# A change to a kernel

A Trainium2 kernel in Tile for eight cores. Each change is traced through the code before it is run; then its result is given, and at the end why.

## The inputs

From the reference program:

~~~python
D_MODEL = 1024
BATCH = 1
SEQ = 512
DEPTH = 1
MEM_LEN = 256
MOBA_HEADS = 8
MOBA_HEAD_DIM = 64
MOBA_BLOCK = 256
MOBA_TOPK = 3
FOX_HEADS = 8
FOX_HEAD_DIM = 64
MEM_HEADS = 4
MEM_HEAD_DIM = 128
Q_BLOCK = 128
ROPE_THETA = 500000.0
ROPE_FRACTION_DIV = 4
N_BRANCHES = 3
D_FF = ((-((-8 * D_MODEL) // 3)) + 255) // 256 * 256
NORM_EPS = 1e-6
MOBA_WIDTH = MOBA_HEADS * MOBA_HEAD_DIM
FOX_WIDTH = FOX_HEADS * FOX_HEAD_DIM
MEM_WIDTH = MEM_HEADS * MEM_HEAD_DIM
IN_SIZES = (MOBA_WIDTH,) * 3 + (FOX_WIDTH,) * 3 + (FOX_HEADS, MEM_WIDTH) + (D_MODEL,) * N_BRANCHES
D_IN = sum(IN_SIZES)
kernel_name = "hybrid_moba_fox_memory_layer"
_drawn_inputs = setup_float32
def setup_float32(seed: int = 0) -> dict:
    key = jax.random.key(0)
    ks = jax.random.split(key, 24)
    L = DEPTH
    def normal(k, shape, scale):
        return jax.random.normal(k, shape, jnp.float32) * scale
    def gain(k, shape):
        return 1.0 + 0.1 * jax.random.normal(k, shape, jnp.float32)
    return {
        "x": normal(ks[0], (BATCH, SEQ, D_MODEL), 1.0),
        "mem": normal(ks[1], (BATCH, MEM_LEN, D_MODEL), 1.0),
        "g_mix": gain(ks[2], (L, D_MODEL)),
        "w_in": normal(ks[3], (L, D_MODEL, D_IN), D_MODEL ** -0.5),
        "b_forget": 4.0 + 0.5 * jax.random.normal(ks[4], (L, FOX_HEADS), jnp.float32),
        "g_q_moba": gain(ks[5], (L, MOBA_HEAD_DIM)),
        "g_k_moba": gain(ks[6], (L, MOBA_HEAD_DIM)),
        "g_q_fox": gain(ks[7], (L, FOX_HEAD_DIM)),
        "g_k_fox": gain(ks[8], (L, FOX_HEAD_DIM)),
        "g_q_mem": gain(ks[9], (L, MEM_HEAD_DIM)),
        "g_k_mem": gain(ks[10], (L, MEM_HEAD_DIM)),
        "g_mem": gain(ks[11], (L, D_MODEL)),
        "w_mem_kv": normal(ks[12], (L, D_MODEL, 2 * MEM_WIDTH), D_MODEL ** -0.5),
        "w_br_moba": normal(ks[13], (L, MOBA_WIDTH, D_MODEL), MOBA_WIDTH ** -0.5),
        "w_br_fox": normal(ks[14], (L, FOX_WIDTH, D_MODEL), FOX_WIDTH ** -0.5),
        "w_br_mem": normal(ks[15], (L, MEM_WIDTH, D_MODEL), MEM_WIDTH ** -0.5),
        "w_out": normal(ks[16], (L, D_MODEL, D_MODEL), D_MODEL ** -0.5),
        "g_ffn": gain(ks[17], (L, D_MODEL)),
        "w_gate": normal(ks[18], (L, D_MODEL, D_FF), D_MODEL ** -0.5),
        "w_up": normal(ks[19], (L, D_MODEL, D_FF), D_MODEL ** -0.5),
        "w_down": normal(ks[20], (L, D_FF, D_MODEL), D_FF ** -0.5),
    }
def setup_float32(seed=0):
    import zlib
    import numpy as np
    out = dict(_drawn_inputs(seed))
    spreads = {}
    factors = {'g_q_moba': 5.983,
     'g_k_moba': 5.891,
     'g_q_fox': 4.584,
     'g_k_fox': 4.977,
     'g_q_mem': 8.0,
     'g_k_mem': 8.0,
     'g_mem': 6.234}
    for name, (base, spread) in spreads.items():
        noise = np.random.default_rng([zlib.crc32(name.encode()), seed]).standard_normal(out[name].shape)
        drawn = base * np.exp(spread * noise) if base else spread * noise
        out[name] = jnp.asarray(drawn.astype(out[name].dtype))
    for name, factor in factors.items():
        out[name] = (out[name] * factor).astype(out[name].dtype)
    return out
def setup_inputs():
    return {k: jnp.asarray(v).astype(jnp.bfloat16) for k, v in setup_float32(0).items()}
~~~

## The kernel

This version passes the check below.

~~~python
from contextlib import ExitStack
import ml_dtypes
import numpy as np
from concourse import mybir, bass
bf = mybir.dt.bfloat16
f32 = mybir.dt.float32
AF = mybir.ActivationFunctionType
OP = mybir.AluOpType
AX = mybir.AxisListType
G = [list(range(8))]
ALL = ("core_a", "core_b", "hbm")
EPS = 1e-6
def input_shard_spec():
    return {
        "w_br_moba": (None, None, ALL),
        "w_br_fox": (None, None, ALL),
        "w_br_mem": (None, None, ALL),
        "w_out": (None, None, ALL),
        "w_gate": (None, None, ALL),
        "w_up": (None, None, ALL),
        "w_down": (None, ALL, None),
    }
def kernel(tc, ins, outs):
    _body(tc, ins, outs)
def _body(tc, ins, outs):
    nc = tc.nc
    V, S, P, T = nc.vector, nc.scalar, nc.gpsimd, nc.tensor
    x, mem, w = ins["x"], ins["mem"], ins["w_in"]
    out = outs[0]
    S.preload_act_table_set("natural_log_exp_and_others")
    def after(a, *bs):
        for b in bs:
            tc.add_manual_dep(a.ins, b.ins.name, mybir.DependencyInfo(mybir.DependencyClass.NoSync, mybir.DependencyReason.DATA),
                              reason="engine order")
    ii = np.arange(128)
    cb = np.zeros((128, 5, 128), np.float32)
    cb[:, 0] = np.eye(128)
    cb[:, 1] = (ii[:, None] <= ii[None, :]) * -1.0
    cb[:, 2] = -1.0
    cb[:, 3] = (ii[None, :] > ii[:, None]) * -1e30
    cb[:, 4] = 2 * np.eye(128)
    inv = 1.0 / (500000.0 ** (np.arange(8) * 2.0 / 16))
    ang = (np.arange(512)[:, None] * inv[None, :])
    cf = np.zeros((128, 2, 4, 16), np.float32)
    for t in range(4):
        a = ang[t * 128:(t + 1) * 128]
        cf[:, 0, t] = np.concatenate([np.cos(a), np.cos(a)], 1)
        cf[:, 1, t] = np.concatenate([np.sin(a), -np.sin(a)], 1)
    cbd = nc.inline_tensor(cb.reshape(128, 640).astype(ml_dtypes.bfloat16))
    cfd = nc.inline_tensor(cf.reshape(128, 128))
    es = ExitStack()
    sb = es.enter_context(tc.sbuf_pool(name="sb", bufs=1))
    wk = es.enter_context(tc.sbuf_pool(name="wk", bufs=2))
    w1 = es.enter_context(tc.sbuf_pool(name="w1", bufs=1))
    banks = [es.enter_context(tc.psum_pool(name=f"bank{i}", bufs=1)) for i in range(8)]
    def bank(i, shape, dt=f32):
        return banks[i].tile(shape, dt, name=f"b{i}", tag="b")
    yall = [sb.tile([128, 8, 256], bf, name=f"yall{c}") for c in range(2)]
    ycall = sb.tile([128, 8, 256], bf, name="ycall")
    mall = [sb.tile([128, 8, 128], bf, name=f"ma{c}") for c in range(4)]
    x2all = [sb.tile([128, 8, 128], bf, name=f"xa{c}") for c in range(4)]
    drs = [sb.tile([128, 8, 128], bf, name=f"dr{rt}") for rt in range(4)]
    fas = [sb.tile([128, 8, 128], bf, name=f"fa{rt}") for rt in range(4)]
    every = [*yall, ycall, *mall, *x2all, *drs, *fas]
    cc = es.enter_context(tc.collective(replica_groups=G, shared_outs=[e[:] for e in every], sems=len(every)))
    left = list(cc.sems)
    def bcast(dst, src, pat, kind="repeat"):
        r = left.pop(0)
        inc = cc.remote_dma_broadcast_einops(dst, src, remote_sem=r, **{kind: pat})
        cc.wait_inc(r, inc, acquire=[dst])
    idt = sb.tile([128, 128], bf, name="idt")
    S.dma_start(out=idt[:], in_=cbd[:, 0:128])
    cbt = sb.tile([128, 4, 128], bf, name="cbt")
    idb, tri, triones, msk, id2 = idt[:], cbt[:, 0, :], cbt[:, 0:2, :], cbt[:, 2, :], cbt[:, 3, :]
    m1 = cbt[:, 1, :]
    xs = [sb.tile([128, 1024], bf, name=f"xs{t}") for t in range(4)]
    ms = [sb.tile([128, 1024], bf, name=f"ms{t}") for t in range(2)]
    wq = [sb.tile([128, 8, 194 - 2 * b], bf, name=f"wq{b}") for b in range(2)]
    V.memset(wq[0][:, :, 193:194], 0.0)
    wmk = sb.tile([128, 8, 128], bf, name="wmk")
    wmv = sb.tile([128, 8, 128], bf, name="wmv")
    wc = sb.tile([128, 8, 128], bf, name="wc")
    def cols(src, o, n):
        return src[0, :, bass.ds(o, n)].rearrange("(k p) c -> p k c", p=128)
    def load_x(t):
        nc.sync.dma_start(out=xs[t][:], in_=x[0, 128 * t:128 * t + 128, :])
    def load_m(t):
        nc.sync.dma_start(out=ms[t][:], in_=mem[0, 128 * t:128 * t + 128, :])
    load_x(0)
    load_x(1)
    pid = nc.sync.partition_id()
    pidv = nc.vector.partition_id()
    h2 = pid // 2
    for b in range(2):
        for j in range(3):
            nc.sync.dma_start(out=wq[1 - b][:, :, j * 64:j * 64 + 64],
                              in_=cols(w, pid * 64 + (b * 3 + j) * 512, 64))
        if b == 0:
            nc.sync.dma_start(out=wq[0][:, :, 192:193], in_=cols(w, pid + 3072, 1))
    bfo = sb.tile([128, 1], bf, name="bfo")
    nc.sync.dma_start(out=bfo[:], in_=ins["b_forget"][0:1, bass.ds(pid, 1)].to_broadcast([128, 1]))
    load_x(2)
    cft = sb.tile([128, 2, 4, 16], f32, name="cft")
    nc.sync.dma_start(out=cft[:].rearrange("p a b c -> p (a b c)"), in_=cfd[:, :])
    grope = sb.tile([128, 2, 16], bf, name="grope")
    nc.sync.dma_start(out=grope[:, 0, :], in_=ins["g_q_moba"][0:1, 0:16].to_broadcast([128, 16]))
    nc.sync.dma_start(out=grope[:, 1, :], in_=ins["g_k_moba"][0:1, 0:16].to_broadcast([128, 16]))
    nc.sync.dma_start(out=wmk[:], in_=cols(ins["w_mem_kv"], h2 * 128, 128))
    load_x(3)
    nc.sync.dma_start(out=wc[:], in_=cols(w, h2 * 128 + 3080, 128))
    nc.sync.dma_start(out=cbt[:].rearrange("p a b -> p (a b)"), in_=cbd[:, 128:640])
    load_m(0)
    load_m(1)
    gmemb = sb.tile([128, 2, 128], bf, name="gmemb")
    nc.sync.dma_start(out=gmemb[:, 0, :], in_=ins["g_q_mem"][0:1, :].to_broadcast([128, 128]))
    nc.sync.dma_start(out=gmemb[:, 1, :], in_=ins["g_k_mem"][0:1, :].to_broadcast([128, 128]))
    nc.sync.dma_start(out=wmv[:], in_=cols(ins["w_mem_kv"], h2 * 128 + 512, 128))
    grA = sb.tile([16, 128], bf, name="grA")
    S.dma_start(out=grA[0:8, :], in_=ins["g_mix"][0].rearrange("(k p) -> k p", p=128))
    S.dma_start(out=grA[8:16, :], in_=ins["g_mem"][0].rearrange("(k p) -> k p", p=128))
    grB = sb.tile([10, 128], bf, name="grB")
    P.dma_start(out=grB[0:1, 64:128], in_=ins["g_q_moba"][0:1, :])
    P.dma_start(out=grB[0:1, 0:64], in_=ins["g_q_fox"][0:1, :])
    P.dma_start(out=grB[1:2, 64:128], in_=ins["g_k_moba"][0:1, :])
    P.dma_start(out=grB[1:2, 0:64], in_=ins["g_k_fox"][0:1, :])
    P.dma_start(out=grB[2:10, :], in_=ins["g_ffn"][0].rearrange("(k p) -> k p", p=128))
    wg = sb.tile([128, 8, 384], bf, name="wg")
    for b in range(3):
        nc.sync.dma_start(out=wg[:, :, b * 128:b * 128 + 128],
                          in_=w[0, :, bass.ds(pid * 128 + 3592 + 1024 * b, 128)].rearrange("(k p) c -> p k c", p=128))
    wbr = sb.tile([128, 8, 128], bf, name="wbr")
    nc.sync.dma_start(out=wbr[64:128], in_=ins["w_br_moba"][0].rearrange("(r d) c -> d r c", d=64))
    nc.sync.dma_start(out=wbr[0:64], in_=ins["w_br_fox"][0].rearrange("(r d) c -> d r c", d=64))
    wbc = sb.tile([128, 4, 128], bf, name="wbc")
    nc.sync.dma_start(out=wbc[:], in_=ins["w_br_mem"][0].rearrange("(r d) c -> d r c", d=128))
    xo = sb.tile([128, 4, 128], bf, name="xo")
    nc.sync.dma_start(out=xo[:], in_=x[0, :, bass.ds(pid * 128, 128)].rearrange("(t p) c -> p t c", p=128))
    wo = sb.tile([128, 8, 128], bf, name="wo")
    nc.sync.dma_start(out=wo[:], in_=ins["w_out"][0].rearrange("(r d) c -> d r c", d=128))
    wgu = sb.tile([128, 2, 8, 352], bf, name="wgu")
    nc.sync.dma_start(out=wgu[:, 0], in_=ins["w_gate"][0].rearrange("(k p) c -> p k c", p=128))
    nc.sync.dma_start(out=wgu[:, 1], in_=ins["w_up"][0].rearrange("(k p) c -> p k c", p=128))
    wdn = sb.tile([128, 3, 1024], bf, name="wdn")
    nc.sync.dma_start(out=wdn[:, 0:2, :], in_=ins["w_down"][0, 0:256, :].rearrange("(k p) c -> p k c", p=128))
    nc.sync.dma_start(out=wdn[0:96, 2, :], in_=ins["w_down"][0, 256:352, :])
    with tc.manual_schedule():
        wz = sb.tile([128, 512], bf, name="wz")
        V.memset(wz[:], 0.0)
        ones = sb.tile([128, 1], bf, name="ones")
        V.memset(ones[:], 1.0)
        sel = sb.tile([33, 128], bf, name="sel")
        V.memset(sel[:], 0.0)
        V.memset(sel[0:1, :], 1.0)
        V.memset(sel[32:33, :], 1.0)
        cka = sb.tile([33, 512], bf, name="cka")
        V.memset(cka[:], 0.0)
        halfp = sb.tile([128, 1], f32, name="halfp")
        V.memset(halfp[:], -0.5)
        epst = sb.tile([128, 1], f32, name="epst")
        V.memset(epst[:], EPS)
        one1 = sb.tile([128, 1], f32, name="one1")
        V.memset(one1[:], 1.0)
        def warm(n):
            d = bank(7, [128, 512])
            for _ in range(n):
                T.matmul(d[:], lhsT=wz[:, 0:128], rhs=wz[:], start=True, stop=True)
        warm(9)
        gT = sb.tile([128, 26], f32, name="gT")
        gps = bank(6, [128, 16], bf)
        T.transpose(gps[:], grA[:], idb[0:16, 0:16])
        V.tensor_copy(gT[:, 0:16], gps[:])
        gqk = sb.tile([128, 128], f32, name="gqk")
        ropeC = sb.tile([128, 4, 2, 16], f32, name="ropeC")
        ropeS = sb.tile([128, 4, 2, 16], f32, name="ropeS")
        gqc = sb.tile([128, 1], f32, name="gqc")
        gkc = sb.tile([128, 1], f32, name="gkc")
        stat = sb.tile([128, 8, 3], f32, name="stat")
        xT = sb.tile([128, 4, 8, 128], bf, name="xT")
        mT = sb.tile([128, 2, 8, 128], bf, name="mT")
        def stats(i, src):
            sq = w1.tile([128, 1024], bf, name="sqj")
            S.activation(sq[:], src, AF.Square, accum_out=stat[:, i, 0:1])
        def rstat(i, n):
            V.tensor_scalar(stat[:, i:i + n, 2], stat[:, i:i + n, 0], EPS / 1024, EPS * EPS, OP.mult, OP.add)
            S.activation(stat[:, i:i + n, 1], stat[:, i:i + n, 0], AF.Ln, bias=epst[:], scale=1.0 / 1024)
            S.activation(stat[:, i:i + n, 1], stat[:, i:i + n, 1], AF.Exp, scale=-0.5)
        tps = {}
        fillers = []
        def gap():
            if fillers:
                fillers.pop(0)()
        def transp(key, src, b):
            tps[key] = tp = bank(b, [128, 8, 128], bf)
            for k in range(8):
                T.transpose(tp[:, k, :], src[:, k * 128:k * 128 + 128], idb)
        qT = [sb.tile([128, 2, 128], bf, name=f"qT{t}") for t in range(2)]
        kT = sb.tile([128, 4, 128], bf, name="kT")
        vv = [sb.tile([128, 2, 64], bf, name=f"vv{t}") for t in range(4)]
        lfh = sb.tile([128, 4], bf, name="lfh")
        lfl = sb.tile([128, 4], bf, name="lfl")
        ymf = [sb.tile([128, 256], bf, name=f"ymf{c}") for c in range(2)]
        def heads(pj):
            return pj[:, 0:512].rearrange("p (b c) -> p b c", b=2)
        class Pair:
            def __init__(self, p):
                self.p = p
                self.pj = [None, None]
            def proj(self, i, b):
                if self.pj[i] is None:
                    self.pj[i] = bank(2 * self.p + i, [128, 512])
                n = 193 - b
                for k in range(8):
                    T.matmul(self.pj[i][:, 256 * b:256 * b + n], lhsT=xT[:, 2 * self.p + i, k, :], rhs=wq[b][:, k, 0:n],
                             start=(k == 0), stop=(k == 7))
            def norm_sq(self, i):
                if i == 0:
                    self.sq = w1.tile([128, 2, 4, 64], f32, name="sqq")
                S.activation(self.sq[:, i].rearrange("p (b s) d -> p b (s d)", b=2), heads(self.pj[i])[:, :, 0:128], AF.Square)
            def norm_ss(self):
                p, pj = self.p, self.pj
                ps = slice(2 * p, 2 * p + 2)
                ss = wk.tile([128, 2, 4], f32, name="ss")
                V.tensor_reduce(ss[:].rearrange("p t a -> p (t a)"), self.sq[:].rearrange("p t a d -> p (t a) d"), axis=AX.X, op=OP.add)
                gap()
                V.scalar_tensor_tensor(ss[:], ss[:], 1.0 / 64, stat[:, ps, 2].unsqueeze(2).to_broadcast([128, 2, 4]), OP.mult, OP.add)
                self.sc = wk.tile([128, 2, 4], f32, name="sc")
                S.activation(self.sc[:], ss[:], AF.Ln)
                S.activation(self.sc[:], self.sc[:], AF.Exp, scale=-0.5)
            def forget(self):
                p, pj = self.p, self.pj
                ps = slice(2 * p, 2 * p + 2)
                self.z = wk.tile([128, 2], f32, name="z")
                self.fa = wk.tile([128, 2], f32, name="fa")
                for i in range(2):
                    V.scalar_tensor_tensor(self.z[:, i:i + 1], pj[i][:, 192:193], stat[:, 2 * p + i, 1:2], bfo[:], OP.mult, OP.add)
                gap()
                V.scalar_tensor_tensor(self.fa[:], self.z[:], -1.0, self.z[:], OP.mult, OP.min)
                S.activation(self.fa[:], self.fa[:], AF.Exp)
                S.activation(self.fa[:], self.fa[:], AF.Ln, bias=one1[:])
            def scale(self):
                p, pj, sc = self.p, self.pj, self.sc
                self.qk = qk = wk.tile([128, 2, 2, 2, 64], bf, name="qk")
                for i in range(2):
                    V.tensor_tensor(qk[:, i].rearrange("p s b d -> p b s d"),
                                    heads(pj[i])[:, :, 0:128].rearrange("p b (s d) -> p b s d", s=2),
                                    sc[:, i].rearrange("p (b s) -> p b s", b=2).unsqueeze(3).to_broadcast([128, 2, 2, 64]), OP.mult)
                ra = w1.tile([128, 2, 2, 2, 16], f32, name="ra")
                xr = qk[:, :, :, 1, 0:16]
                gap()
                V.tensor_tensor(ra[:, 0], xr, ropeC[:, 2 * p:2 * p + 2], OP.mult)
                V.tensor_tensor(ra[:, 1], xr, ropeS[:, 2 * p:2 * p + 2], OP.mult)
                gap()
                V.tensor_tensor(qk[:, :, :, 1, 0:8], ra[:, 0, :, :, 0:8], ra[:, 1, :, :, 8:16], OP.add)
                V.tensor_tensor(qk[:, :, :, 1, 8:16], ra[:, 0, :, :, 8:16], ra[:, 1, :, :, 0:8], OP.add)
            def lf(self):
                p, fa, z = self.p, self.fa, self.z
                V.scalar_tensor_tensor(fa[:], z[:], 0.0, fa[:], OP.min, OP.subtract)
                gap()
                V.tensor_copy(lfh[:, 2 * p:2 * p + 2], fa[:])
                gap()
                V.tensor_tensor(lfl[:, 2 * p:2 * p + 2], fa[:], lfh[:, 2 * p:2 * p + 2], OP.subtract)
            def vals(self):
                for i in range(2):
                    S.activation(vv[2 * self.p + i][:], heads(self.pj[i])[:, :, 128:192], AF.Copy, scale=stat[:, 2 * self.p + i, 1:2])
            def turn(self, bk, bq):
                p, qk = self.p, self.qk
                tk, tq = bank(bk, [128, 2, 128], bf), bank(bq, [128, 2, 128], bf)
                for s, d in ((1, tk), (0, tq)):
                    for i in range(2):
                        T.transpose(d[:, i, :], qk[:, i, s].rearrange("p b d -> p (b d)"), idb)
                V.tensor_scalar(kT[:, 2 * p:2 * p + 2, :], tk[:], gkc[:], None, OP.mult)
                S.activation(qT[p][:], tq[:], AF.Copy, scale=gqc[:])
            def cums(self, b):
                p = self.p
                ck = bank(b, [33, 2, 128])
                n = 0
                for t_ in range(2 * p + 2):
                    for l in (lfh, lfl):
                        lhs = l[:, t_:t_ + 1].to_broadcast([128, 33])
                        if t_ < 2 * p:
                            T.matmul(ck[:], lhsT=lhs, rhs=m1.unsqueeze(1).to_broadcast([128, 2, 128]), start=(n == 0), stop=False)
                        elif t_ == 2 * p:
                            T.matmul(ck[:], lhsT=lhs, rhs=triones, start=(n == 0), stop=False)
                        else:
                            T.matmul(ck[:, 1, :], lhsT=lhs, rhs=tri, start=False, stop=(l is lfl))
                        n += 1
                self.ck = ck
            def cums_hi(self):
                p, ck = self.p, self.ck
                c0 = slice(256 * p, 256 * p + 256)
                self.ckf = ckf = ck[:].rearrange("p a b -> p (a b)")
                self.tb = tb = wk.tile([33, 256], bf, name="tb")
                S.copy(tb[32:33], ckf[32:33])
                S.copy(cka[0:1, c0], ckf[0:1])
            def cums_lo(self):
                c0 = slice(256 * self.p, 256 * self.p + 256)
                V.tensor_tensor(cka[32:33, c0], self.ckf[32:33], self.tb[32:33], OP.subtract)
        class Attn:
            def __init__(self, t, *bs):
                self.t, self.n, self.bs = t, 128 * (t + 1), bs
                self.nm = w1.tile([128, 2], f32, name=f"nm{t}")
                self.rs = w1.tile([128, 2], f32, name=f"rs{t}")
                self.pr = sb.tile([128, 2, 128 * (t + 1)], bf, name=f"pr{t}")
                self.s = [None, None]
            def scores(self):
                t, n = self.t, self.n
                self.s = [bank(b, [128, n])[:] for b in self.bs]
                for h in (1, 0):
                    T.matmul(self.s[h], lhsT=qT[t // 2][h * 64:h * 64 + 64, t % 2, :],
                             rhs=kT[h * 64:h * 64 + 64, 0:t + 1, :].rearrange("p a b -> p (a b)"), start=True, stop=False)
                for h in (1, 0):
                    T.matmul(self.s[h][:, n - 128:n], lhsT=idb, rhs=msk, start=False, stop=(h == 1))
                T.matmul(self.s[0], lhsT=sel[:], rhs=cka[:, 0:n], start=False, stop=True)
            def top(self, hs=(1, 0)):
                for h in hs:
                    V.tensor_reduce(self.nm[:, h:h + 1], self.s[h], axis=AX.X, op=OP.max, negate=True)
            def exp(self, hs=(1, 0)):
                for h in hs:
                    S.activation(self.pr[:, h, :], self.s[h], AF.Exp, bias=self.nm[:, h:h + 1], accum_out=self.rs[:, h:h + 1])
            def inv(self):
                self.ri = sb.tile([128, 2], f32, name=f"ri{self.t}")
                V.reciprocal(self.ri[:], self.rs[:])
            def diag(self, E):
                self.dg = sb.tile([128, 2, 128], bf, name=f"dg{self.t}")
                for h in (1, 0):
                    E.tensor_scalar(self.dg[:, h, :], idb, self.ri[:, h:h + 1], None, OP.mult)
            def turn(self, *bs):
                t = self.t
                self.pt = [None, None]
                if len(bs) == 1:
                    self.one = bank(bs[0], [128, 2, t + 1, 128])
                    self.pt = [self.one[:, 0], self.one[:, 1]]
                else:
                    self.one = None
                    self.pt = [bank(b, [128, t + 1, 128])[:] for b in bs]
                for h in (1, 0):
                    for j in range(t + 1):
                        T.matmul(self.pt[h][:, j, :], lhsT=self.pr[:, h, j * 128:j * 128 + 128], rhs=self.dg[:, h, :], start=True, stop=True)
            def evac(self, act=True):
                p = sb.tile([128, 2, self.t + 1, 128], bf, name=f"ptb{self.t}")
                self.pts = [p[:, 0], p[:, 1]]
                if self.one is not None:
                    (S.copy if act else V.tensor_copy)(p[:], self.one[:])
                else:
                    q = sb.tile([128, self.t + 1, 128], bf, name=f"pta{self.t}")
                    self.pts[1] = q[:]
                    (S.copy if act else V.tensor_copy)(q[:], self.pt[1])
                    S.copy(p[:, 0], self.pt[0])
            def pv(self, b):
                t = self.t
                self.y = y = bank(b, [128, 128])
                for h in (1, 0):
                    for j in range(t + 1):
                        T.matmul(y[h * 64:h * 64 + 64, :], lhsT=vv[j][:, h, :], rhs=self.pts[h][:, j], start=(j == 0), stop=(j == t))
            def done(self):
                t = self.t
                V.tensor_copy(ymf[t // 2][:, (t % 2) * 128:(t % 2) * 128 + 128], self.y[:])
        wkl = sb.tile([128, 8, 128], bf, name="wkl")
        wcl = sb.tile([128, 8, 128], bf, name="wcl")
        wkh = sb.tile([128, 8, 128], bf, name="wkh")
        wch = sb.tile([128, 8, 128], bf, name="wch")
        xhT = sb.tile([128, 2, 8, 128], bf, name="xhT")
        ftmp = [sb.tile([128, 8, 128], f32, name=f"ftmp{i}") for i in range(2)]
        def fold1(src, go, tmp):
            P.tensor_tensor(tmp[:], src[:], gT[:, go:go + 8].unsqueeze(2).to_broadcast([128, 8, 128]), OP.mult)
        def fold2(tmp, hi, lo):
            P.tensor_tensor(lo[:], tmp[:], hi[:], OP.subtract)
        def foldhi(src, go, hi, ks, act=False):
            for k in ks:
                if act:
                    S.activation(hi[:, k, :], src[:, k, :], AF.Copy, scale=gT[:, go + k:go + k + 1])
                else:
                    V.tensor_scalar(hi[:, k, :], src[:, k, :], gT[:, go + k:go + k + 1], None, OP.mult)
        hv = pidv % 2
        mv = sb.tile([128, 2, 128], bf, name="mv")
        yc = sb.tile([128, 256], bf, name="yc")
        class Mem:
            def __init__(self):
                self.pj, self.hi, self.lo, self.ss, self.sc, self.th, self.tl, self.t2, self.tt = [[None, None] for _ in range(9)]
                for g in range(2):
                    self.hi[g], self.lo[g] = [sb.tile([128, 2, 128], bf, name=f"hl{n}{g}") for n in "ab"]
            def proj(self, g, b):
                self.pj[g] = pj = bank(b, [128, 2, 128])
                src, hi, lo = ((mT, wkh, wkl), (xhT, wch, wcl))[g]
                for i in range(2):
                    for k in range(8):
                        T.matmul(pj[:, i, :], lhsT=src[:, i, k, :], rhs=hi[:, k, :], start=(k == 0), stop=False)
                        T.matmul(pj[:, i, :], lhsT=src[:, i, k, :], rhs=lo[:, k, :], start=False, stop=(k == 7))
            def projv(self, b):
                pv = bank(b, [128, 2, 128])
                for i in range(2):
                    for k in range(8):
                        T.matmul(pv[:, i, :], lhsT=mT[:, i, k, :], rhs=wmv[:, k, :], start=(k == 0), stop=(k == 7))
                self.pvv = pv
            def vals(self):
                for i in range(2):
                    S.activation(mv[:, i], self.pvv[:, i], AF.Copy, scale=stat[:, 4 + i, 1:2])
            def norm_sq(self, g):
                self.sq = w1.tile([128, 2, 128], f32, name=f"sqm{g}")
                S.activation(self.sq[:], self.pj[g][:], AF.Square)
            def norm_ss(self, g):
                ss = wk.tile([128, 2], f32, name=f"ssm{g}")
                V.tensor_reduce(ss[:], self.sq[:], axis=AX.X, op=OP.add)
                V.scalar_tensor_tensor(ss[:], ss[:], 1.0 / 128, stat[:, 4 + 2 * g:6 + 2 * g, 2], OP.mult, OP.add)
                self.sc[g] = sc = wk.tile([128, 2], f32, name=f"scm{g}")
                S.activation(sc[:], ss[:], AF.Ln)
                S.activation(sc[:], sc[:], AF.Exp, scale=-0.5)
            def kfin(self):
                kf = w1.tile([128, 2, 128], f32, name="kf")
                for i in range(2):
                    V.scalar_tensor_tensor(kf[:, i], self.pj[0][:, i], self.sc[0][:, i:i + 1], gqk[:], OP.mult, OP.mult)
                self.pj[0] = kf
            def high(self, g):
                S.copy(self.hi[g][:], self.pj[g][:])
            def low(self, g):
                V.tensor_tensor(self.lo[g][:], self.pj[g][:], self.hi[g][:], OP.subtract)
            def turn(self, g, b):
                self.tt[g] = bank(b, [128, 2, 2, 128], bf)
                for j, s_ in enumerate((self.hi[g], self.lo[g])):
                    for i in range(2):
                        T.transpose(self.tt[g][:, j, i, :], s_[:, i, :], idb)
            def evac(self, g):
                self.t2[g] = t2 = sb.tile([128, 2, 2, 128], bf, name=f"hlt{g}")
                V.tensor_copy(t2[:], self.tt[g][:])
                self.th[g], self.tl[g] = t2[:, 0], t2[:, 1]
            def scores(self, b):
                self.s = s = bank(b, [128, 2, 256])
                (kh, qh), (kl, ql) = self.th, self.tl
                for t in range(2):
                    for n, (q, k) in enumerate(((qh, kh), (qh, kl), (ql, kh))):
                        T.matmul(s[:, t, :], lhsT=q[:, t, :], rhs=k.rearrange("p a b -> p (a b)"), start=(n == 0), stop=(n == 2))
            def top(self):
                mx = w1.tile([128, 2], f32, name="mxm")
                V.tensor_reduce(mx[:], self.s[:], axis=AX.X, op=OP.max)
                self.nm = w1.tile([128, 2], f32, name="nmm")
                V.scalar_tensor_tensor(self.nm[:], mx[:], -1.0, self.sc[1][:], OP.mult, OP.mult)
            def exp(self):
                self.pr = w1.tile([128, 2, 256], bf, name="prm")
                self.rs = rs = w1.tile([128, 2], f32, name="rsm")
                for t in range(2):
                    S.activation(self.pr[:, t], self.s[:, t, :], AF.Exp, bias=self.nm[:, t:t + 1], scale=self.sc[1][:, t:t + 1],
                                 accum_out=rs[:, t:t + 1])
            def diag(self):
                ri = wk.tile([128, 2], f32, name="ri")
                V.reciprocal(ri[:], self.rs[:])
                gap()
                self.dg = w1.tile([128, 2, 128], bf, name="dgm")
                for t in range(2):
                    V.tensor_scalar(self.dg[:, t, :], idb, ri[:, t:t + 1], None, OP.mult)
            def pturn(self, b):
                self.pt = pt = bank(b, [128, 2, 256])
                for t in range(2):
                    for j in range(2):
                        T.matmul(pt[:, j, t * 128:t * 128 + 128], lhsT=self.pr[:, t, j * 128:j * 128 + 128], rhs=self.dg[:, t, :],
                                 start=True, stop=True)
            def pevac(self):
                self.pts = w1.tile([128, 2, 256], bf, name="ptsm")
                V.tensor_copy(self.pts[:], self.pt[:])
            def out(self, b):
                y = bank(b, [128, 256])
                for j in range(2):
                    T.matmul(y[:], lhsT=mv[:, j], rhs=self.pts[:, j, :], start=(j == 0), stop=(j == 1))
                V.tensor_copy(yc[:], y[:])
        rb = sb.tile([128, 4], bf, name="rb")
        rbc = sb.tile([128, 512], f32, name="rbc")
        th = [sb.tile([128, 3, 256], bf, name=f"th{c}") for c in range(2)]
        gas = {}
        def rows_r(b):
            rbp = bank(b, [128, 512])
            for t in range(4):
                T.matmul(rbp[:, t * 128:t * 128 + 128], lhsT=rb[:, t:t + 1].to_broadcast([128, 128]), rhs=idb, start=True, stop=True)
            S.copy(rbc[:], rbp[:])
        def fold_wg(b):
            P.tensor_tensor(wg[:, :, b * 128:b * 128 + 128], wg[:, :, b * 128:b * 128 + 128],
                            gT[:, 0:8].unsqueeze(2).to_broadcast([128, 8, 128]), OP.mult)
        pefill = []
        def pgap(n=1):
            for _ in range(n):
                if pefill:
                    pefill.pop(0)()
        def gate(b, c, bk):
            def mm(k):
                if k == 0:
                    gas[b, c] = bank(bk, [128, 256])
                T.matmul(gas[b, c][:], lhsT=wg[:, k, b * 128:b * 128 + 128], rhs=xT[:, 2 * c:2 * c + 2, k, :], start=(k == 0), stop=(k == 7))
            pefill.extend([lambda k=k: mm(k) for k in range(8)])
        def gate_mul(b, c):
            gs = w1.tile([128, 256], bf, name=f"gs{b}{c}")
            V.tensor_tensor(gs[:], gas[b, c][:], rbc[:, 256 * c:256 * c + 256], OP.mult)
            gas[b, c] = gs
        def gate_act(b, c):
            S.activation(th[c][:, b, :], gas[b, c][:], AF.Tanh, scale=0.5)
        mms, zs, zcs = {}, {}, {}
        def branch(c, b0, b1):
            z = [bank(b0, [128, 256]), bank(b1, [128, 256])]
            for r in range(8):
                for h in range(2):
                    T.matmul(z[h][:], lhsT=wbr[h * 64:h * 64 + 64, r, :], rhs=yall[c][h * 64:h * 64 + 64, r, :],
                             start=(r == 0), stop=(r == 7))
            zs[c] = z
        def branch_mul(c):
            z = zs[c]
            mm = [wk.tile([128, 256], bf, name=f"mm{b}") for b in range(3)]
            V.scalar_tensor_tensor(mm[0][:], th[c][:, 0, :], 1.0, z[1][:], OP.add, OP.mult)
            V.scalar_tensor_tensor(mm[1][:], th[c][:, 1, :], 1.0, z[0][:], OP.add, OP.mult)
            V.tensor_tensor(mm[2][:], mm[0][:], mm[1][:], OP.add)
            mms[c] = mm[2]
        FF = ((0, 128), (128, 128), (256, 96))
        rsl = [slice(rt * 128, rt * 128 + 128) for rt in range(4)]
        st = [dict() for _ in range(4)]
        r2 = [sb.tile([128, 1], f32, name=f"r2{rt}") for rt in range(4)]
        x2o = [sb.tile([128, 128], bf, name=f"x2o{c}") for c in range(4)]
        def merge(rt, b):
            zc = bank(b, [128, 128])
            c, t = rt // 2, rt % 2
            for r in range(4):
                T.matmul(zc[:], lhsT=wbc[:, r, :], rhs=ycall[:, 2 * r + c, t * 128:t * 128 + 128], start=(r == 0), stop=(r == 3))
            zcs[rt] = zc
        def merge_mul(rt):
            c, t = rt // 2, rt % 2
            m2 = wk.tile([128, 128], bf, name="m2")
            V.scalar_tensor_tensor(m2[:], th[c][:, 2, t * 128:t * 128 + 128], 1.0, zcs[rt][:], OP.add, OP.mult)
            mg = sb.tile([128, 128], bf, name=f"mg{rt}")
            V.tensor_tensor(mg[:], m2[:], mms[c][:, t * 128:t * 128 + 128], OP.add)
            bcast(mall[rt][:], mg[:], "R p f -> S p R f")
        def proj_out(rt, b):
            xp = bank(b, [128, 128])
            T.matmul(xp[:], lhsT=xo[:, rt, :], rhs=id2, start=True, stop=False)
            for r in range(8):
                T.matmul(xp[:], lhsT=wo[:, r, :], rhs=mall[rt][:, r, :], start=False, stop=(r == 7))
            S.activation(x2o[rt][:], xp[:], AF.Copy, scale=0.5)
            bcast(x2all[rt][:], x2o[rt][:], "R p f -> S p R f")
        def sq2(rt):
            st[rt]["sq"] = sq = wk.tile([128, 8, 128], bf, name="sq2")
            V.tensor_tensor(sq[:], x2all[rt][:], x2all[rt][:], OP.mult)
        def sums(rt, b):
            sq = st[rt]["sq"]
            ssp = bank(b, [128, 1])
            for k in range(8):
                T.matmul(ssp[:], lhsT=sq[:, k, :], rhs=ones[:], start=(k == 0), stop=(k == 7))
            rr = r2[rt][:]
            V.tensor_scalar(rr, ssp[:], 1.0 / 1024, EPS, OP.mult, OP.add)
            P.tensor_tensor(rr, rr, halfp[:], OP.pow)
        def up(rt, i, b):
            st[rt][i] = gu = bank(b, [128, 352])
            for k in range(8):
                T.matmul(gu[:], lhsT=x2all[rt][:, k, :], rhs=wgu[:, i, k, :], start=(k == 0), stop=(k == 7))
        def silu(rt):
            st[rt]["sg"] = sg = wk.tile([128, 352], bf, name="sg")
            S.activation(sg[:], st[rt][0][:], AF.Silu, scale=r2[rt][:])
        def mul(rt):
            st[rt]["act"] = act = wk.tile([128, 352], bf, name="act")
            V.scalar_tensor_tensor(act[:], st[rt][1][:], r2[rt][:], st[rt]["sg"][:], OP.mult, OP.mult)
        def turn(rt, b):
            act = st[rt]["act"]
            ta = bank(b, [128, 3, 128], bf)
            for i, (o, n) in enumerate(FF):
                T.transpose(ta[0:n, i, :], act[:, o:o + n], idb)
            st[rt]["aT"] = aT = wk.tile([128, 3, 128], bf, name="aT")
            S.copy(aT[:, 0:2, :], ta[:, 0:2, :])
            S.copy(aT[0:96, 2, :], ta[0:96, 2, :])
        def down(rt, *bs):
            aT = st[rt]["aT"]
            db = wk.tile([128, 8, 128], bf, name="db")
            dbf = db[:].rearrange("p a b -> p (a b)")
            o0 = 0
            for j, b in enumerate(bs):
                w_ = 512 if j == 0 or len(bs) == 2 else 256
                dn = bank(b, [128, w_])
                for i, (o, n) in enumerate(FF):
                    T.matmul(dn[:], lhsT=aT[0:n, i, :], rhs=wdn[0:n, i, o0:o0 + w_], start=(i == 0), stop=(i == 2))
                if j == 1:
                    V.tensor_copy(dbf[:, o0:o0 + w_], dn[:])
                else:
                    S.copy(dbf[:, o0:o0 + w_], dn[:])
                o0 += w_
            bcast(drs[rt][:], db[:], "R p S f -> S p R f", "rearrange")
        def fin_v(rt, b):
            d = drs[rt]
            fo = bank(b, [128, 128])
            T.matmul(fo[:], lhsT=x2o[rt][:], rhs=idb, start=True, stop=True)
            t4 = w1.tile([128, 4, 128], f32, name="t4")
            V.tensor_tensor(t4[:], d[:, 0:4], d[:, 4:8], OP.add)
            t2 = w1.tile([128, 2, 128], f32, name="t2")
            V.tensor_tensor(t2[:], t4[:, 0:2], t4[:, 2:4], OP.add)
            t1 = w1.tile([128, 128], f32, name="t1")
            V.tensor_tensor(t1[:], t2[:, 0], fo[:], OP.add)
            fs = wk.tile([128, 128], bf, name="fs")
            V.tensor_tensor(fs[:], t1[:], t2[:, 1], OP.add)
            bcast(fas[rt][:], fs[:], "R p f -> S p R f")
            nc.sync.dma_start(out=out[0, rt * 128:rt * 128 + 128, :], in_=fas[rt][:].rearrange("p a b -> p (a b)"))
        def fin(rt, b):
            fo = bank(b, [128, 128])
            T.matmul(fo[:], lhsT=x2o[rt][:], rhs=idb, start=True, stop=False)
            for r in range(8):
                T.matmul(fo[:], lhsT=idb, rhs=drs[rt][:, r, :], start=False, stop=(r == 7))
            fs = wk.tile([128, 128], bf, name="fs")
            V.tensor_copy(fs[:], fo[:])
            bcast(fas[rt][:], fs[:], "R p f -> S p R f")
            nc.sync.dma_start(out=out[0, rt * 128:rt * 128 + 128, :], in_=fas[rt][:].rearrange("p a b -> p (a b)"))
        transp("x0", xs[0], 4)
        V.tensor_copy(xT[:, 0], tps["x0"][:])
        stats(0, xs[0][:])
        transp("x1", xs[1], 5)
        V.tensor_copy(xT[:, 1], tps["x1"][:])
        stats(1, xs[1][:])
        rstat(0, 2)
        own = sb.tile([128, 1], f32, name="own")
        V.tensor_copy(own[:], stat[:, bass.ds(hv, 1), 0])
        warm(7)
        pa, pb = Pair(0), Pair(1)
        for b in (1, 0):
            for k in range(8):
                V.tensor_scalar(wq[b][:, k, :], wq[b][:, k, :], gT[:, k:k + 1], None, OP.mult)
            if b == 1:
                pa.proj(0, b)
                pa.proj(1, b)
                transp("x2", xs[2], 4)
        stats(2, xs[2][:])
        pa.proj(0, 0)
        V.tensor_copy(xT[:, 2], tps["x2"][:])
        pa.norm_sq(0)
        pa.proj(1, 0)
        gps2 = bank(6, [128, 10], bf)
        T.transpose(gps2[:], grB[:], idb[0:10, 0:10])
        pa.norm_sq(1)
        for i in range(2):
            for tab, k in ((ropeC, 0), (ropeS, 1)):
                P.tensor_tensor(tab[:, :, i, :], cft[:, k, :, :], grope[:, i, :].unsqueeze(1).to_broadcast([128, 4, 16]), OP.mult)
        fold1(wmk, 8, ftmp[0])
        foldhi(wmk, 8, wkh, range(4))
        stats(3, xs[3][:])
        pa.norm_ss()
        pb.proj(0, 0)
        transp("x3", xs[3], 5)
        pb.proj(0, 1)
        fillers += [lambda k=k: foldhi(wmk, 8, wkh, [k]) for k in range(4, 8)]
        gap()
        S.copy(xT[:, 3], tps["x3"][:])
        pa.scale()
        gap()
        fold1(wc, 0, ftmp[1])
        fold2(ftmp[0], wkh, wkl)
        pa.vals()
        rstat(2, 2)
        pb.norm_sq(0)
        pa.forget()
        V.tensor_copy(gT[:, 16:26], gps2[:])
        fillers += [lambda k=k: foldhi(wc, 0, wch, [k]) for k in range(8)]
        gap()
        V.tensor_scalar(gqc[:], gT[:, 16:17], 0.125, None, OP.mult)
        V.tensor_copy(gkc[:], gT[:, 17:18])
        gap()
        V.memset(gqc[64:80, :], 0.125)
        V.memset(gkc[64:80, :], 1.0)
        pa.lf()
        V.tensor_copy(rb[:], stat[:, 0:4, 1])
        pb.proj(1, 0)
        pb.proj(1, 1)
        pb.norm_sq(1)
        pa.turn(4, 5)
        transp("m0", ms[0], 6)
        transp("m1", ms[1], 7)
        S.copy(mT[:, 0], tps["m0"][:])
        pb.norm_ss()
        V.tensor_copy(mT[:, 1], tps["m1"][:])
        pa.cums(0)
        while fillers:
            gap()
        P.tensor_tensor(gqk[:], gmemb[:, 0, :], gmemb[:, 1, :], OP.mult)
        P.tensor_scalar(gqk[:], gqk[:], 128 ** -0.5, None, OP.mult)
        fold2(ftmp[1], wch, wcl)
        fold1(wmv, 8, wmv)
        for b in range(3):
            fold_wg(b)
        for i in range(2):
            for k in range(8):
                P.tensor_scalar(wgu[:, i, k, :], wgu[:, i, k, :], gT[:, 18 + k:19 + k], None, OP.mult)
        pa.cums_hi()
        stats(4, ms[0][:])
        rows_r(4)
        stats(5, ms[1][:])
        a0, a1, a2, a3 = Attn(0, 4, 5), Attn(1, 3, 6), Attn(2, 4, 5), Attn(3, 2, 6)
        m = Mem()
        fillers += [pa.cums_lo]
        pb.scale()
        V.tensor_copy(xhT[:], xT[:, bass.ds(hv * 2, 2)])
        pb.forget()
        m.proj(0, 1)
        a0.scores()
        pb.turn(6, 7)
        m.norm_sq(0)
        m.proj(1, 0)
        pb.vals()
        rstat(4, 2)
        V.tensor_copy(stat[:, 6:8, :], stat[:, bass.ds(hv * 2, 2), :])
        pb.lf()
        m.norm_ss(0)
        a0.top()
        a0.exp()
        pb.cums(2)
        m.high(1)
        m.kfin()
        m.low(1)
        m.high(0)
        m.low(0)
        pb.cums_hi()
        a0.inv()
        m.turn(1, 1)
        m.turn(0, 7)
        a0.diag(V)
        m.evac(1)
        m.evac(0)
        m.norm_sq(1)
        pb.cums_lo()
        a1.scores()
        m.norm_ss(1)
        a0.turn(7)
        a1.top()
        a1.exp()
        m.scores(0)
        a0.evac()
        a2.scores()
        m.projv(1)
        m.top()
        a1.inv()
        a1.diag(V)
        m.exp()
        m.vals()
        a0.pv(7)
        a1.turn(3)
        a3.scores()
        a2.top((1,))
        a0.done()
        m.diag()
        a1.evac()
        a2.top((0,))
        a2.exp()
        m.pturn(0)
        m.pevac()
        a1.pv(3)
        a3.top((1,))
        a1.done()
        bcast(yall[0][:], ymf[0][:], "R p f -> S p R f")
        gate(0, 0, 7)
        gate(1, 0, 4)
        gate(2, 0, 5)
        pgap(2)
        m.out(1)
        bcast(ycall[:], yc[:], "R p f -> S p R f")
        a3.top((0,))
        a3.exp()
        pre = S.preload_act_table_set("silu_and_others")
        a2.inv()
        a2.diag(V)
        pgap(6)
        gate_mul(0, 0)
        pgap(8)
        gate_mul(1, 0)
        pgap(8)
        gate_mul(2, 0)
        a2.turn(0, 1)
        a2.evac(False)
        a3.inv()
        a3.diag(V)
        for b in range(3):
            gate_act(b, 0)
        branch(0, 7, 4)
        branch_mul(0)
        merge(0, 5)
        a2.pv(3)
        a3.turn(2, 6)
        merge(1, 1)
        merge_mul(0)
        merge_mul(1)
        a2.done()
        a3.evac()
        gate(0, 1, 0)
        gate(1, 1, 3)
        gate(2, 1, 4)
        pgap(8)
        a3.pv(2)
        a3.done()
        bcast(yall[1][:], ymf[1][:], "R p f -> S p R f")
        gate_mul(0, 1)
        gate_act(0, 1)
        pgap(8)
        gate_mul(1, 1)
        gate_act(1, 1)
        proj_out(0, 5)
        proj_out(1, 7)
        pgap(8)
        gate_mul(2, 1)
        gate_act(2, 1)
        branch(1, 6, 1)
        branch_mul(1)
        merge(2, 2)
        merge(3, 0)
        merge_mul(2)
        merge_mul(3)
        up(0, 0, 5)
        up(0, 1, 6)
        sq2(0)
        sums(0, 7)
        proj_out(2, 3)
        proj_out(3, 4)
        silu(0)
        mul(0)
        sq2(1)
        up(1, 0, 1)
        sums(1, 0)
        up(1, 1, 2)
        silu(1)
        mul(1)
        turn(0, 3)
        sq2(2)
        up(2, 0, 5)
        sums(2, 7)
        up(2, 1, 6)
        silu(2)
        mul(2)
        turn(1, 4)
        sq2(3)
        down(0, 0, 1)
        up(3, 0, 2)
        sums(3, 7)
        turn(2, 5)
        up(3, 1, 3)
        silu(3)
        mul(3)
        down(1, 4, 6)
        down(2, 0, 1)
        turn(3, 2)
        fin(0, 7)
        down(3, 5, 3, 4)
        fin(1, 6)
        fin(2, 0)
        fin(3, 1)
    es.close()
~~~

## The check

Each version is built for the chip and then run in the instruction-level simulator with its race detector on. The run must end, and the outputs must be finite and agree with the reference within bounds. A version can fail by a data race, a semaphore race, a deadlock, NaN or inf, wrong values, a read of memory that it has not written, or a refusal by the build. The simulator fills memory that was never written with NaN and refuses most reads of bytes that still belong to an earlier tile. Tile gives a tile its slot at its first write; tiles of one tag take their slots in the order in which the code first writes them, while other ready work may be reordered; a deadlock over slots is found when the kernel is built. The race detector takes semaphore waits and drains, with what follows from them, as order. Queue order serves between TensorE's matmuls and transposes, except in the row-tile case below; on another engine it does not order a compute instruction's write after an earlier compute instruction's read, whatever the distance. It also counts as data races, when nothing orders them, two engines on one PSUM bank and 32-partition quadrant, reads included; two matmuls from different row tiles of one tiling mode into one bank and quadrant; and two Pool instructions in which different Q7 cores both read or both write the same 16 partitions, the cores being counted from each operand's start partition. A wait on an engine's compute instruction covers its earlier compute instructions. Most reads of SBUF or PSUM bytes last written under another tensor's name are refused, padding included.

## Change 1, to the kernel above

~~~diff
--- before.py
+++ after.py
@@ -180,8 +180,11 @@
         def stats(i, src):
             sq = w1.tile([128, 1024], bf, name="sqj")
             S.activation(sq[:], src, AF.Square, accum_out=stat[:, i, 0:1])
-        def rstat(i, n):
+        def rstat_eps(i, n):
             V.tensor_scalar(stat[:, i:i + n, 2], stat[:, i:i + n, 0], EPS / 1024, EPS * EPS, OP.mult, OP.add)
+        def rstat(i, n, eps=True):
+            if eps:
+                rstat_eps(i, n)
             S.activation(stat[:, i:i + n, 1], stat[:, i:i + n, 0], AF.Ln, bias=epst[:], scale=1.0 / 1024)
             S.activation(stat[:, i:i + n, 1], stat[:, i:i + n, 1], AF.Exp, scale=-0.5)
         tps = {}
@@ -673,9 +676,8 @@
         fold1(wmv, 8, wmv)
         for b in range(3):
             fold_wg(b)
-        for i in range(2):
-            for k in range(8):
-                P.tensor_scalar(wgu[:, i, k, :], wgu[:, i, k, :], gT[:, 18 + k:19 + k], None, OP.mult)
+        for i, k in [(0, k) for k in range(8)] + [(1, k) for k in range(4)]:
+            P.tensor_scalar(wgu[:, i, k, :], wgu[:, i, k, :], gT[:, 18 + k:19 + k], None, OP.mult)
         pa.cums_hi()
         stats(4, ms[0][:])
         rows_r(4)
@@ -691,69 +693,70 @@
         pb.turn(6, 7)
         m.norm_sq(0)
         m.proj(1, 0)
-        pb.vals()
-        rstat(4, 2)
-        V.tensor_copy(stat[:, 6:8, :], stat[:, bass.ds(hv * 2, 2), :])
+        rstat_eps(4, 2)
+        V.tensor_copy(stat[:, 6:8, 2], stat[:, bass.ds(hv * 2, 2), 2])
         pb.lf()
         m.norm_ss(0)
         a0.top()
-        a0.exp()
-        pb.cums(2)
         m.high(1)
         m.kfin()
         m.low(1)
         m.high(0)
         m.low(0)
-        pb.cums_hi()
-        a0.inv()
+        pb.cums(2)
         m.turn(1, 1)
         m.turn(0, 7)
+        pb.cums_hi()
+        m.evac(1)
+        m.norm_sq(1)
+        m.evac(0)
+        a0.exp()
+        a1.scores()
+        pb.cums_lo()
+        m.norm_ss(1)
+        m.scores(0)
+        a0.inv()
         a0.diag(V)
-        m.evac(1)
-        m.evac(0)
-        m.norm_sq(1)
-        pb.cums_lo()
-        a1.scores()
-        m.norm_ss(1)
+        m.top()
+        m.exp()
         a0.turn(7)
-        a1.top()
-        a1.exp()
-        m.scores(0)
-        a0.evac()
         a2.scores()
         m.projv(1)
-        m.top()
+        pb.vals()
+        rstat(4, 2, False)
+        a1.top()
+        m.diag()
+        a1.exp()
+        a0.evac()
+        m.vals()
+        m.pturn(0)
         a1.inv()
         a1.diag(V)
-        m.exp()
-        m.vals()
+        m.pevac()
+        a2.top((1,))
         a0.pv(7)
+        a3.scores()
+        a2.exp((1,))
+        a2.top((0,))
+        a2.exp((0,))
         a1.turn(3)
-        a3.scores()
-        a2.top((1,))
+        a1.evac()
+        m.out(1)
+        bcast(ycall[:], yc[:], "R p f -> S p R f")
         a0.done()
-        m.diag()
-        a1.evac()
-        a2.top((0,))
-        a2.exp()
-        m.pturn(0)
-        m.pevac()
-        a1.pv(3)
-        a3.top((1,))
-        a1.done()
-        bcast(yall[0][:], ymf[0][:], "R p f -> S p R f")
         gate(0, 0, 7)
         gate(1, 0, 4)
         gate(2, 0, 5)
-        pgap(2)
-        m.out(1)
-        bcast(ycall[:], yc[:], "R p f -> S p R f")
-        a3.top((0,))
+        pgap(3)
+        a1.pv(3)
+        a1.done()
+        bcast(yall[0][:], ymf[0][:], "R p f -> S p R f")
+        a3.top()
         a3.exp()
         pre = S.preload_act_table_set("silu_and_others")
         a2.inv()
         a2.diag(V)
-        pgap(6)
+        pgap(5)
         gate_mul(0, 0)
         pgap(8)
         gate_mul(1, 0)
@@ -774,6 +777,8 @@
         merge_mul(0)
         merge_mul(1)
         a2.done()
+        for k in range(4, 8):
+            V.tensor_scalar(wgu[:, 1, k, :], wgu[:, 1, k, :], gT[:, 18 + k:19 + k], None, OP.mult)
         a3.evac()
         gate(0, 1, 0)
         gate(1, 1, 3)
~~~

### Trace

1. Hunks in order.
 - `rstat` is split: `rstat_eps(i, n)` (Vector, column 2 of `stat`), and `rstat(i, n, eps=True)` keeps the Ln/Exp pair on column 1.
 - The Pool scaling of `wgu` falls from 16 slices to 12: (0, 0..7) and (1, 0..3).
 - The attention and memory middle section is reordered. `pb.vals()` moves from before `pb.cums(2)` to after `m.projv(1)`. `rstat(4, 2, False)` moves with it, and `rstat_eps(4, 2)` stays early. The copy into `stat[:, 6:8, :]` shrinks to column 2. Banks touched: 0 to 7, all of tag `b` with one slot each. Collective sends: `ycall` now goes before `yall[0]`.
 - `pgap(2)`, `pgap(6)` become `pgap(3)`, `pgap(5)`.
 - Four Vector `tensor_scalar` on `wgu[:, 1, 4..7, :]` are added after `a2.done()`.

2. `stat`. `rstat_eps(4, 2)` reads `stat[:, 4:6, 0]`, written by `stats(4, ...)` and `stats(5, ...)` earlier, and writes column 2. `m.norm_ss(0)` reads `stat[:, 4:6, 2]`, which is ready. `m.norm_ss(1)` reads `stat[:, 6:8, 2]`. The copy takes `bass.ds(hv * 2, 2)`, rows 0-1 or 2-3, of column 2, written by `rstat(0, 2)` and `rstat(2, 2)`. Does anything read column 0 or 1 of rows 6 and 7? `Mem.vals` reads `stat[:, 4 + i, 1:2]`, rows 4 and 5 only; the query side uses `self.sc[1]`. No reader is left without its bytes. `m.vals()` follows `rstat(4, 2, False)`, so column 1 of rows 4 and 5 is written first.

3. `wgu`. Pool covers k = 0..7 for i = 0 and k = 0..3 for i = 1; Vector covers i = 1, k = 4..7. That is 8 + 4 + 4 = 16 slices, each once. The scale is `gT[:, 22:23]` to `gT[:, 25:26]`, inside the columns 16..25 written from `gps2`. The operands are bf16 in SBUF with an fp32 `[128, 1]` scalar, the form already used for `wq`. The first reader is `up(0, 1, 6)`, after the additions. This closes.

4. Gate fillers. Three `gate` calls queue 24 matmuls, and `pgap` takes 3 + 5 before `gate_mul(0, 0)`, then 8 and 8. The first group ends at exactly 8, as with 2 + 6. No matmul is left over.

5. Now the moved `pb.vals()`. Its code is `S.activation(vv[2 * self.p + i][:], heads(self.pj[i])[:, :, 128:192], AF.Copy, ...)`. For `pb`, `p = 1`. `proj` made `self.pj[i] = bank(2 * self.p + i, [128, 512])`, so `pj[0]` lives in bank 2 and `pj[1]` in bank 3, one slot each. The other readers, `norm_sq`, `scale` and `forget`, are all earlier. `pb.vals()` is therefore the last accessor of both tiles.

6. Is either bank retaken before that last read? In the new order the following comes first:
 - `pb.cums(2)`: `ck = bank(b, [33, 2, 128])` with b = 2; its first matmul is the first write of a new tile in bank 2.
 - `a1.scores()`: `a1 = Attn(1, 3, 6)`, so `s[0]` is a new tile in bank 3.
 - Later `m.projv(1)`, then `pb.vals()`.

 In the old order `pb.vals()` stood before both. The new `ck` cannot have the bank 2 slot until `pj[0]` is released, and the release depends on every accessor, `pb.vals()` included.

7. Can `pb.vals()` run early all the same? Its inputs are ready: `stat[:, 2:4, 1]` comes from `rstat(2, 2)`, and `pj` was finished by `pb.proj(1, 1)`. Only its place on ScalarE matters. The section is under `with tc.manual_schedule():`, whose body calls the engines in the order wanted. The Trainium skill's PSUM page says that the ScalarE queue is strict FIFO, so an instruction behind a blocked one does not start.

8. ScalarE order between those points: `m.norm_sq(0)`, the Ln/Exp of `m.norm_ss(0)`, `m.high(1)`, `m.high(0)`, then `pb.cums_hi()`, with `S.copy(tb[32:33], ckf[32:33])` and `S.copy(cka[0:1, c0], ckf[0:1])`. Both copies read `ck`. After them come `m.norm_sq(1)`, `a0.exp()`, the rest, and only then `pb.vals()`.

9. The cycle by hand:
 - TensorE: the first matmul of `pb.cums(2)` waits for the release of `pj[0]` in bank 2.
 - That release waits for `pb.vals()` with i = 0 on ScalarE.
 - On ScalarE `pb.vals()` stands behind `pb.cums_hi()`.
 - `pb.cums_hi()` waits for the matmuls of `pb.cums(2)`.

 No semaphore value or timing breaks this ring; every member needs another to finish first. Bank 3 adds a second one: `a1.scores()` waits for `pj[1]`, read by `pb.vals()`, while ScalarE must first pass `m.exp()`, whose `m.scores(0)` stands behind `a1.scores()` on TensorE.

10. Could it instead show as a read of bytes of another tile? The slot is given only after the earlier tile's accessors, so the new write does not overtake the old read. The schedule stalls instead, and slot deadlocks are found at build.

11. Further bank handovers, in new order:
 - Bank 0: `m.scores(0)` after `m.norm_sq(1)`, `m.high(1)` and `m.low(1)`; `m.pturn(0)` after `m.top()` and `m.exp()`; `a2.turn(0, 1)` after `m.pevac()`.
 - Bank 1: `m.turn(1, 1)` after `m.kfin()`; `m.projv(1)` after `m.evac(1)`; `m.out(1)` after `m.vals()`.
 - Bank 7: `a0.turn(7)` after `m.evac(0)`; `a0.pv(7)` after `a0.evac()`; gate 0 after `a0.done()`.
 - Banks 4 and 5: `a2.scores()` after `a0.exp()`; gates after both `a2.exp` calls.
 - Bank 6: `a3.scores()` after `a1.exp()`.
 - Bank 3 later: `a1.turn(3)` after `a1.exp()`, `a1.pv(3)` after `a1.evac()`.

 All are consistent; only banks 2 and 3 at the `pj` handover are inverted.

12. Other reordered data. `cka` columns 256..511 are filled by `pb.cums_hi()` and `pb.cums_lo()` before `a2.scores()` and `a3.scores()`. `a1.scores()` precedes `pb.cums_lo()` but reads only `cka[:, 0:256]`, filled by `pa`. `vv[2]` and `vv[3]`, written by the late `pb.vals()`, are first read in `a2.pv(3)`. `a2.exp((1,))` follows `a2.top((1,))`, and `exp` takes `hs`. In `bcast`, `left.pop(0)` gives each send its own semaphore, so swapping `ycall` and `yall[0]` leaves one per destination.

13. Weighing. The `stat` split, the `wgu` split, the gate counts and the sends hold. The fault is `pb.vals()` placed after `pb.cums(2)`, `pb.cums_hi()` and `a1.scores()`: a slot cycle through TensorE and ScalarE, certain when the written order is kept. Only a scheduler hoisting `pb.vals()` above `pb.cums_hi()` would avoid it, which the manual schedule makes unlikely. The forecast is a deadlock, found at build.

Verdict before the run: it deadlocks (chance of passing: 7 in 100).

### Result

The version deadlocked.

~~~text
concourse.bass_interp.DeadlockException: Deadlock detected!
Tile b2_716 (needed by I-717, InstMatmult from kernel.py::284) is waiting for a slot of tag 'b' of pool 'bank2' (bufs=1); all of that tag's slots are held by b2_419.
If the tiles on a line above must be live at the same time, raise bufs= for their tag or give some of them another tag.
Core 0, ins I-718, InstMatmult from kernel.py::284 deadlocked waiting for instruction I-717, InstMatmult from kernel.py::284 to start in instruction I-718
Core 0, ins I-719, InstMatmult from kernel.py::284 deadlocked waiting for instruction I-718, InstMatmult from kernel.py::284 to start in instruction I-719
Core 0, ins I-721, InstMatmult from kernel.py::286 deadlocked waiting for instruction I-720, InstMatmult from kernel.py::284 to start in instruction I-721
Core 0, ins I-722, InstMatmult from kernel.py::286 deadlocked waiting for instruction I-721, InstMatmult from kernel.py::286 to start in instruction I-722
Core 0, ins I-723, InstMatmult from kernel.py::288 deadlocked waiting for instruction I-722, InstMatmult from kernel.py::286 to start in instruction I-723
Core 0, ins I-724, InstMatmult from kernel.py::288 deadlocked waiting for instruction I-723, InstMatmult from kernel.py::288 to start in instruction I-724
Core 0, ins I-724, InstMatmult from kernel.py::288 deadlocked waiting for instruction I-722, InstMatmult from kernel.py::286 to start in instruction I-724
Core 0, ins I-726, InstMatmult from kernel.py::424 deadlocked waiting for instruction I-724, InstMatmult from kernel.py::288 to start in instruction I-726
Core 0, ins I-727, InstMatmult from kernel.py::424 deadlocked waiting for instruction I-726, InstMatmult from kernels/tile_own_2
~~~

## Trying a fix

Step 9 found it: `b2_716`, wanted by I-717, is the `ck` of `pb.cums(2)`, and `b2_419` is likely `pj[0]`, held for `pb.vals()`. The repair needs both reads ahead of `pb.cums(2)`; directly before it keeps the delay and also frees bank 3 for `a1.scores()`.

~~~diff
--- before.py
+++ after.py
@@ -704,4 +704,5 @@
         m.high(0)
         m.low(0)
+        pb.vals()
         pb.cums(2)
         m.turn(1, 1)
@@ -723,5 +724,4 @@
         a2.scores()
         m.projv(1)
-        pb.vals()
         rstat(4, 2, False)
         a1.top()
~~~

Both `pj` tiles of `pb` get their last reader before `ck` and the scores of `a1` retake banks 2 and 3, and `pb.vals()` needs only `stat` values and projections already written. The other handovers in the new order all have their readers first. The edit adds no tile or count. What remains is a hidden fault in the swapped sends, the dynamic copy of column 2 or the Vector scaling of `wgu`; a pass is likely. Chance of passing: 90 in 100.

The patched version passed the check.

The pass shows that both reads ahead of `pb.cums(2)` are enough; the patched version was not run on a chip. It does not show that both must stand there, as the try says. By the rings of step 9, the read of `pj[0]` has to stand ahead of `pb.cums_hi()` on ScalarE, and the read of `pj[1]` ahead of `m.exp()`. It cures the fault for the check and adds no wait beyond the slot order. It keeps only the part of the delay that ends at `pb.cums(2)`, and gives up the delay of `pb.vals()` past `pb.cums_hi()` and `a0.exp()`, while `rstat(4, 2, False)` stays late. The old place after `m.proj(1, 0)` would also serve. No hunk was tested alone.

## Why change 1 failed

The rule is the check's: a tile takes its slot at its first write, and in a one-slot pool that waits for every access of the tile before it. The manual schedule keeps ScalarE's instructions in the written order, so the last read cannot pass a blocked copy. Before the change `pb.vals()` stood ahead of `pb.cums(2)` and `a1.scores()`, which kept banks 2 and 3 free of a ring.

On a chip. The build stops while the instructions are being ordered, so no program exists and nothing reaches a chip.

The trace in hindsight. Step 9 decided it, and it holds.

Step 12 is false in "are first read in `a2.pv(3)`" for `vv[3]`. With t = 2, `pv` runs j = 0, 1, 2 and reads `vv[0]` to `vv[2]`; `vv[3]` is first read in `a3.pv(2)`. The conclusion there survives.

The second ring of step 9, through bank 3, follows from the code, but the message names bank 2, so no run showed it apart. The patched version lacks it, since `pb.vals()` again precedes `a1.scores()`. The result settles the doubt in step 13: no hoisting of `pb.vals()` saved the build.

To carry over. When a hand-ordered kernel moves the last access of a tile, find the next tile that takes its slot. Check that the moved access does not sit, on its in-order engine, behind an instruction that needs the new tile, or that needs work queued behind the new tile's first write.
